# A change to a kernel

A Trainium2 kernel in raw Bass. Each change is traced through the code before it is run; then its result is given, and at the end why.

## The inputs

From the reference program:

~~~python
D_MODEL = 1024
BATCH = 1
SEQ = 512
DEPTH = 1
DEC_BATCH = 8
DEC_SEQ = 4
PAST_LEN = 1024
PAGE_SIZE = 128
EPS = 1e-6
SSD_HEAD_DIM = 64
SSD_INNER = D_MODEL
SSD_HEADS = SSD_INNER // SSD_HEAD_DIM
SSD_GROUPS = 4
SSD_HPG = SSD_HEADS // SSD_GROUPS
SSD_STATE = 128
SSD_CONV = 4
SSD_CHUNK = 128
SSD_CONV_DIM = SSD_INNER + 2 * SSD_GROUPS * SSD_STATE
ATT_HEADS = 8
ATT_HEAD_DIM = 128
ATT_KV_HEADS = 2
ATT_GROUP = ATT_HEADS // ATT_KV_HEADS
IDX_HEADS = 8
IDX_DIM = 64
TOPK_MAX = 256
Q_BLOCK = 128
N_BUCKETS = 32
MAX_DISTANCE = 128
SC_WIDTH = D_MODEL
SC_KERNEL = 3
N_EXPERT_GROUPS = 4
EXPERTS_PER_GROUP = 8
N_EXPERTS = N_EXPERT_GROUPS * EXPERTS_PER_GROUP
EXPERT_FF = 256
TOP_K_EXPERTS = 2
N_IN = sum(IN_SIZES)
kernel_name = "hybrid_ssd_dsa_shortconv_hmoe_step"
F32 = jnp.float32
~~~

The reference program's inputs, by name, type and shape:

~~~text
x_prompt: float32 [1, 512, 1024]
x_sample: float32 [8, 4, 1024]
c_prompt: float32 [1, 1024]
c_sample: float32 [8, 1024]
cache_k: float32 [1, 80, 128, 2, 128]
cache_v: float32 [1, 80, 128, 2, 128]
cache_kidx: float32 [1, 80, 128, 64]
state_ssm: float32 [1, 8, 16, 64, 128]
state_ssm_conv: float32 [1, 8, 3, 2048]
state_sc_conv: float32 [1, 8, 2, 1024]
page_table: int32 [8, 8]
ada_w: float32 [1, 1024, 6144]
ada_b: float32 [1, 6144]
norm1_w: float32 [1, 1024]
norm2_w: float32 [1, 1024]
w_in: float32 [1, 1024, 11352]
ssm_conv_w: float32 [1, 4, 2048]
ssm_conv_b: float32 [1, 2048]
ssm_dt_bias: float32 [1, 16]
ssm_a_log: float32 [1, 16]
ssm_d: float32 [1, 16]
ssm_norm_w: float32 [1, 1024]
sc_conv_w: float32 [1, 3, 1024]
rel_bias: float32 [32, 8]
w_out_ssm: float32 [1, 1024, 1024]
w_out_att: float32 [1, 1024, 1024]
w_out_sc: float32 [1, 1024, 1024]
w_o: float32 [1, 1024, 1024]
router_group_w: float32 [1, 1024, 4]
router_expert_w: float32 [1, 1024, 32]
exp_w_gate: float32 [1, 32, 1024, 256]
exp_w_up: float32 [1, 32, 1024, 256]
exp_w_down: float32 [1, 32, 256, 1024]
final_norm_w: float32 [1024]
~~~

## The kernel

This version passes the check below. Parts that the changes do not touch are left out, as marked.

~~~python
from collections import defaultdict
from contextlib import ExitStack
import numpy as np
import concourse.bass as bass
from concourse import mybir
F32 = mybir.dt.float32
I32 = mybir.dt.int32
U32 = mybir.dt.uint32
ACT = mybir.ActivationFunctionType
ALU = mybir.AluOpType
AX = mybir.AxisListType.X
P = 128
D = 1024
DC = D // P
SEQ = 512
QT = SEQ // P
NB, NS = 8, 4
NEW = NB * NS
NT = SEQ + NEW
HALF = NT // 2
NSEQ = 1 + NB
# ... lines 22 to 26 left out
H_ATT, DH, KV = 8, 128, 2
# ... lines 28 to 33 left out
K_SSD, K_SC = 4, 3
# ... lines 35 to 40 left out
NP = NE // 2
# ... lines 42 to 127 left out
        self.eng, self.sem, self.counts = eng, sem, counts
# ... lines 129 to 135 left out
    def at(self, start, *dims, parts=P, base=0):
        n = int(np.prod(dims))
        assert start + n <= self.size, (start, dims, self.size)
        v = self.t[base:base + parts, start:start + n]
        if len(dims) == 2:
            v = v.rearrange("p (a b) -> p a b", b=dims[1])
        if len(dims) == 3:
            v = v.rearrange("p (a b c) -> p a b c", b=dims[1], c=dims[2])
        return v
def build(nc, ins, outs):
    ctx = ExitStack()
    with ctx:
        in_use = []
        def sem(name):
            in_use.append(nc.alloc_semaphore(name=name))
            return in_use[-1]
# ... lines 152 to 159 left out
        A = Arena(ctx.enter_context(nc.sbuf_tensor("arena", [P, size], F32)), size)
# ... lines 161 to 168 left out
        def param(name, parts=P):
            at, w = PARAM_AT[name]
            return A.at(a_param + at, w, parts=parts)
        mods = A.at(take(48 * NSEQ), 48, NSEQ)
# ... lines 173 to 183 left out
        xT = A.at(a_x, DC, NT)
# ... lines 185 to 205 left out
        psum = ctx.enter_context(nc.psum_tensor("psum", [P, 8, 512], F32))
        pair = [psum[:, 2 * i:2 * i + 2, 0:HALF] for i in range(4)]
        QUARTERS = tuple((NEW * j, NEW) for j in range(4))
        QUARTER = NT // 4
# ... lines 210 to 283 left out
        def weight_sum(dve, n, sums, k, link, order=(0, 1)):
# ... lines 285 to 370 left out
        with nc.Block() as block:
            @block.sync
            def _(sp):
                first_params, first_consts = PARAM_AT["norm2"][0], CONST_AT["upto"][0]
                sp.dma_start(A.at(a_param, first_params), ins["params"][:, 0:first_params]).then_inc(s_par, 16)
                for n in range(4):
                    load_tile(sp, n)
                sp.dma_start(A.at(a_const, first_consts), ins["consts"][:, 0:first_consts]).then_inc(s_in, 16)
                for n in range(4, RING):
                    load_tile(sp, n)
                sp.dma_start(xT, ins["x"]).then_inc(s_x, 16)
                load_tiles(sp, RING, T_KI + 3)
                sp.dma_start(A.at(a_const + first_consts, CONST_W - first_consts),
                             ins["consts"][:, first_consts:CONST_W]).then_inc(s_in, 16)
                sp.dma_start(A.at(a_param + first_params, PARAM_W - first_params),
                             ins["params"][:, first_params:PARAM_W]).then_inc(s_in, 16)
                load_tiles(sp, T_KI + 3, T_KI + RING)
            @block.scalar
            def _(act):
# ... lines 390 to 392 left out
                def rows_out(g):
                    act.wait_ge(w_used, 4 * g + 4)
                    act.activation(mrow1[:, g * 512:g * 512 + 512], psum[:, ROWS_BANK[g], :],
                                   ACT.Copy).then_inc(s_mrow1, 1)
# ... lines 397 to 401 left out
                for c in range(DC):
                    act.activation(sqT[:, c, :], xT[:, c, :], ACT.Square).then_inc(s_sq, 1)
                act.wait_ge(s_ss, 1)
                act.activation(rstd, psum[:, 0, 0:QUARTER], ACT.Sqrt, bias=eps_col[:, 0:1],
                               scale=1.0 / D).then_inc(s_std, 1)
                rows_out(2)
                for c in range(DC):
# ... lines 409 to 412 left out
                    act.activation(hT[:, c, 0:SEQ], sqT[:, c, 0:SEQ], ACT.Identity,
                                   bias=mods[:, c, 0:1], scale=gain[:, 0, c, 0:1]).then_inc(s_h, 1)
            @block.tensor
            def _(pe):
                pe.wait_ge(s_csilu, 1)
                pe.wait_ge(s_pad, 1)
                def turn_rows(g):
                    pe.wait_ge(s_mrow1, g + 1)
                    for n in range(4 * g, 4 * g + 4):
                        mm = pe.matmul(psum[:, TURN_BANK[g], n * NSEQ:(n + 1) * NSEQ],
                                       lhsT=mrow1[:, n * P:n * P + P],
                                       rhs=const("stack")[:, 0:NSEQ], start=True, stop=True)
                    return mm
# ... lines 426 to 438 left out
                turn_rows(1).then_inc(s_modps, 1)
# ... lines 440 to 446 left out
                turn_rows(2).then_inc(s_modps, 1)
# ... lines 448 to 460 left out
                turn_rows(3).then_inc(s_modps, 1)
                first_tile(1, DC).then_inc(w_used, 1)
            @block.vector
            def _(dve):
                link = link_of(dve, v_link1)
                dve.memset(c_silu[:, :, NSEQ:32], 0.0).then_inc(s_pad, 1)
# ... lines 467 to 477 left out
                def x_normed(c):
                    dve.tensor_tensor(quarters(sqT[:, c, :]), quarters(xT[:, c, :]),
                                      psum[:, 0:4, 0:QUARTER], ALU.mult).then_inc(s_xn, 1)
# ... lines 481 to 504 left out
            def _(sp):
                sp.dma_start(page_tab[:], ins["page_table"]).then_inc(s_pt, 16)
                load_tiles(sp, T_KI + RING, T_Q)
                sp.wait_ge(s_ev2, 1)
                write(sp, outs["ki"], kiT[0:D_IDX, :])
                load_tiles(sp, T_Q, T_Z + RING)
                sp.wait_ge(s_took2, 7 * 3)
                write(sp, outs["k"], kT)
                sp.wait_ge(s_ev2, 4)
                write(sp, outs["v"][:, 0:4, :], v_tok[:, 0:4, :])
                write(sp, outs["v"][0:NEW, 4, :], v_tok[0:NEW, 4, :])
            @block.gpsimd
            def _(pool):
                pool.wait_ge(s_pt, 16)
                for a in range(2):
                  with pool.Fori(0, NB // 2) as b:
                    of_seq = [pool.value_load(page_tab[0:1, bass.ds(b * PAGES + (a * (NB // 2) * PAGES + j), 1)],
                                              min_val=0, max_val=POOL - 1) for j in range(PAGES)]
                    for j in range(PAGES):
                        pool.dma_start(
                            kidx[64 * a:64 * a + 64, bass.ds(b, 1), j * PAGE:(j + 1) * PAGE].rearrange(
                                "p a n -> p (a n)"),
                            ins["pages_i"][bass.ds(of_seq[j], 1)].rearrange("a p n -> (a p) n"),
                        ).then_inc(s_kidx, 16)
# ... lines 529 to 607 left out
            def _(act):
# ... lines 609 to 631 left out
                for k, (qt, h) in enumerate(IDX_UNITS):
# ... lines 633 to 636 left out
                    act.activation(rb[:, k % 2, 0:w], psum[:, 4 + k % 4, 0:w], ACT.Relu,
                                   scale=relu_scale).then_inc(s_relu, 1)
# ... lines 639 to 771 left out
            def _(sp):
                load_tiles(sp, T_Z + RING, T_SHORT + RING)
                sp.wait_ge(s_cgst, 8)
                write(sp, outs["sc_conv"], sc_state)
# ... lines 776 to 952 left out
            def _(act):
                def first_out(w):
# ... lines 955 to 958 left out
                    act.activation(parts_of(w)[0], bank3(w, 0), ACT.Copy).then_inc(s_first3, 1)
                def block_out(w):
                    act.wait_ge(s_prod3, 6 * w + 5)
                    row = rows_of(w)[0]
                    if w >= Z_FIRST:
                        if w == Z_FIRST + 2:
                            act.wait_ge(s_out, FIRST_OUTS)
                        act.activation(row[:, 0:HALF], bank3(w, 0), ACT.Copy).then_inc(s_first3, 1)
                    elif w < XB_FIRST:
# ... lines 968 to 972 left out
                        act.activation(row[:, 0:HALF], bank3(w, 0), ACT.Copy).then_inc(s_first3, 1)
                    else:
                        act.activation(row[:, 3:3 + HALF], bank3(w, 0), ACT.Copy).then_inc(s_first3, 1)
                def queries_spread():
                    act.wait_ge(s_qz0, 1)
                    for b in range(NB):
                        for kv in range(KV):
                            last = act.activation(
                                qz[:, kv, b, 16 * kv:16 * kv + 16].rearrange("p (g t) -> p g t", t=NS),
                                qT[:, GRP * kv:GRP * kv + GRP, SEQ + NS * b:SEQ + NS * b + NS], ACT.Copy,
                                scale=DH ** -0.5)
                    last.then_inc(s_qz, 1)
                def conv_first(j):
# ... lines 986 to 991 left out
                    act.activation(cacc[:, j % 2, :], xb[:, m, 0:LX], ACT.Identity,
                                   bias=param("conv_b")[:, m:m + 1],
                                   scale=param("conv_w").rearrange("p (m k) -> p m k", k=K_SSD)[:, m, 0:1]
# ... lines 995 to 999 left out
                for u in range(N_MAIN + 1):
# ... lines 1001 to 1003 left out
                    if u in (1, 2, 4):
# ... lines 1005 to 1009 left out
                        for a in range(2):
                            act.activation(rs[:, 2 * (kc % 2) + a, 0:w], psum[:, 4 + 2 * (kc > 0) + a, 0:w], ACT.Relu,
                                           scale=relu_scale).then_inc(s_srelu, 1)
                    k = u - A0
                    if 3 <= k < NU + 3:
                        qt, h = A_UNITS[k - 3]
                        act.wait_ge(s_pv, k - 2)
                        act.activation(qT[:, h, qt * P:qt * P + P], psum[:, 6, 0:P], ACT.Copy).then_inc(s_o, 1)
                    if 2 <= k < NU + 2:
# ... lines 1019 to 1022 left out
                        act.activation(pt4[:, 0:w], psum[:, 5, 0:w], ACT.Copy).then_inc(s_ptout, 1)
                    if u % 6 == 0 and u:
# ... lines 1025 to 1028 left out
                        act.activation(mrow, psum[:, 7, :], ACT.Copy).then_inc(s_mrow, 1)
                    if u % 2 == 0 and u < 2 * N_SEVEN:
                        first_out(u // 2)
                    if 1 <= k <= NU:
                        w = (A_UNITS[k - 1][0] + 1) * P
                        act.wait_ge(s_esum, k)
                        act.activation(sp4[:, (k - 1) % 3, 0:w], sp4[:, (k - 1) % 3, 0:w], ACT.Copy,
                                       scale=esum[:, k - 1:k]).then_inc(s_prob, 1)
# ... lines 1037 to 1261 left out
            def _(sp):
                sp.wait_ge(s_scd, 8)
                sp.wait_ge(w_used, pair_done(N_SEVEN - 2))
                pages_in(sp, 0)
                sp.wait_ge(s_out, outs_written[0])
            @block.gpsimd
            def _(pool):
                first = [page_numbers(pool, k, 0, 0) for k in range(2)]
                pool.wait_ge(s_scd, 8)
                for k in range(2):
                    pool.wait_ge(w_used, pair_done(N_SEVEN - 2 + k))
                    eight_pages(pool, k, 0, 0, first[k], s_kvs[k] if k else s_kv0)
                pages_in(pool, 1)
# ... lines 1275 to 1373 left out
            def _(act):
# ... lines 1375 to 1392 left out
                for a in range(2):
# ... lines 1394 to 1406 left out
                    else:
# ... lines 1408 to 1410 left out
                        act.activation(cs_rows, psum[:, 4, 0:P], ACT.Copy).then_inc(s_csout, 1)
# ... lines 1412 to 1417 left out
                    act.activation(ptn, psum[0:NEW, 6, 2 * P:3 * P], ACT.Copy).then_inc(s_stout, 1)
# ... lines 1419 to 1421 left out
                    act.activation(o5, psum[:, 6, 0:256], ACT.Copy).then_inc(s_o5, 1)
# ... lines 1423 to 1587 left out
        with nc.Block() as block:
# ... lines 1589 to 1644 left out
            def _(act):
# ... lines 1646 to 1652 left out
                for k, (i, g) in enumerate(C_UNITS):
# ... lines 1654 to 1666 left out
                    if g == 0:
                        act.wait_ge(s_t6b, i + 1)
                        act.activation(btok, psum[:, 0, :], ACT.Copy).then_inc(s_btok, 1)
# ... lines 1670 to 1679 left out
                for a in range(2):
                    act.activation(bm7[:, a, :], psum[:, 3, :], ACT.Copy,
                                   scale=const("quarter_seq")[:, a:a + 1]).then_inc(s_bm, 1)
# ... lines 1683 to 1954 left out
            def _(pool):
                pool.wait_ge(s_gp, 8)
                pool.wait_ge(s_new, NEW_CARRIED)
                pool.wait_ge(s_dec, 1)
                for a, gp in ROUNDS7:
                    for j in (2, 3):
                        st = part_of(a, gp, j).rearrange("p (h n) -> p h n", n=P_SSD)
                        pool.tensor_tensor(st, st, decays_of(a, gp, j), ALU.mult).then_inc(s_stdec, 1)
# ... lines 1963 to 2010 left out
            def _(sp):
                for b in range(NB):
                    sp.wait_ge(s_sud, 8 * (b // 4) + 4 + b % 4 + 1)
                    write(sp, outs["ssm_s"][:, b * D:(b + 1) * D], states[:, b, :])
            @block.sync
            def _(sp):
                sp.wait_ge(s_gy, 1)
                sp.dma_start(merged, short_dram.rearrange("m p n -> p m n")).then_inc(s_shin, 16)
                sp.wait_ge(s_out, outs_written[0])
                load_tiles(sp, T_MERGE + 2 * RING, T_END)
            @block.scalar
            def _(act):
                def sigmoid(e):
                    act.wait_ge(w_used, T_MERGE + 2 * (EARLY + e) + 2)
                    act.activation(halves(sg8[:, e % 2, :]), pairs_of(e)[1], ACT.Sigmoid).then_inc(s_sig, 1)
                act.wait_ge(s_b2ps, 1)
                act.activation(b2seq, psum[0:NSEQ, 2, 0:36], ACT.Copy).then_inc(s_b2seq, 1)
                act.wait_ge(s_ss8, 1)
                act.wait_ge(s_new, NEW_OFF)
                act.activation(rs8, psum[:, 0:2, 0:NT // 2], ACT.Sqrt, bias=eps_col[:, 0:1],
                               scale=1.0 / 256).then_inc(s_std8, 1)
                act.wait_ge(s_b2ps, 2)
                act.activation(b2[:, 0, :], psum[:, 3, 0:36], ACT.Copy)
                act.activation(b2[0:NEW, 1, :], psum[0:NEW, 3, 64:100], ACT.Copy).then_inc(s_b2, 1)
                for e in range(LATE):
                    sigmoid(e)
                for w in range(0, N_SEVEN, 2):
                    act.wait_ge(s_took, 7 * w + 7)
                    act.activation(sgw, sgw, ACT.Sigmoid).then_inc(s_sigw, 1)
            @block.tensor
            def _(pe):
# ... lines 2042 to 2046 left out
                def shift_logits():
                    pe.wait_ge(s_b2seq, 1)
                    pe.wait_ge(s_ad7, 2)
                    pe.matmul(psum[:, 3, 0:36], lhsT=const("ident", NSEQ)[:, 0:1].to_broadcast([NSEQ, P]), rhs=b2seq,
# ... lines 2051 to 2054 left out
                def group_sums():
                    for m in range(8):
                        g = m // 2
                        pe.wait_ge(s_sq8, m + 1)
                        for q in range(4):
                            mm = pe.matmul(psum[32 * q:32 * q + 32, g // 2, (g % 2) * QUARTER:(g % 2 + 1) * QUARTER],
                                           lhsT=const("ones")[:, 0:32], rhs=sq8[m][:, q * QUARTER:(q + 1) * QUARTER],
                                           start=(m % 2 == 0), stop=(m % 2 == 1))
                    mm.then_inc(s_ss8, 1)
                def spread_rstd(r):
# ... lines 2065 to 2069 left out
                    for q in range(4):
                        lo = 32 * q
                        mm = pe.matmul(psum[:, q, 0:2 * QUARTER],
# ... lines 2073 to 2122 left out
            def _(dve):
# ... lines 2124 to 2150 left out
                def normed(r):
                    dve.wait_ge(s_sp8, r + 1)
                    for m in range(4 * r, 4 * r + 4):
                        g = m // 2 % 2
                        dve.scalar_tensor_tensor(in_quarters(zT[:, m, :]), in_quarters(zT[:, m, :]),
                                                 param("ssm_norm")[:, m:m + 1],
                                                 psum[:, 0:4, g * QUARTER:(g + 1) * QUARTER],
# ... lines 2158 to 2198 left out
            def per_seq(cols):
                return cols[:, 1:NSEQ].unsqueeze(2).to_broadcast([P, NB, NS])
            (s_onehot, s_idx, s_gath, s_scat, s_rows, s_xps, s_xsb, s_gu, s_act, s_silu12, s_aps,
             s_asb) = (sem(n) for n in (
                "slot_onehot", "gather_index", "rows_gathered", "rows_scattered", "rows_cleared", "x_turned", "x_out", "gate_up", "act_ready", "silu_ready", "act_turned", "act_out"))
            s_tabi, s_rankdown = sem("table_index"), sem("ranks_lowered")
            s_wtab, v_link12 = sem("weights_out"), v_link6
            s_dn, s_yo, s_gath1, s_scat1, s_passed = (sem(n) for n in (
                "down_ready", "y_staged", "rows_gathered1", "rows_scattered1", "dma_may_start"))
            XG, LAG = 2, 3
            gath = (s_gath, s_gath1)
            a_w = a_xb + DC * NT + 2 * D
            W_BLK = 2 * D
            a_more = size - 2 * W_BLK
            blk = [A.at(at, W_BLK) for at in (
                *(a_q + W_BLK * i for i in range(4)), a_more, a_more + W_BLK, *(a_w + W_BLK * i for i in range(4)),
                a_ring + W_BLK, a_ring + 2 * W_BLK, a_ring, a_ring + 3 * W_BLK,
                a_w - 192 - 2 * W_BLK, a_w - 192 - W_BLK, a_h, a_h + W_BLK,
                a_w - 224 - 3 * W_BLK, a_w + 4 * W_BLK)]
# ... lines 2218 to 2249 left out
            xg_all = A.at(a_e, XG, D)
            xg = [xg_all[:, i, :] for i in range(XG)]
            xgT = A.at(a_e + 2048, DC * P)
            yst = A.at(a_e + 3072, D)
# ... lines 2254 to 2258 left out
            assert a_e + 7680 + 2 * NP == a_w - 192 - 2 * W_BLK and a_e + 5632 == a_w - 224 - 3 * W_BLK
            (s_sq11, s_ss11, s_std11, s_xs, s_xs7, s_xn, s_acc, s_hs11, s_rt, s_rl, s_ge, s_gi, s_pe2,
             s_pe2o) = (sem(n) for n in (
                "squares2", "square_sums2", "std2", "scaled_x", "scaled_x7", "scaled_new", "squares_added", "h2_sample",
                "router_logits", "router_logits_out", "group_exp", "group_args", "expert_exp", "expert_args"))
            s_row_ps, s_row_sb, s_rank, s_slot, s_tabps, s_tabw, s_round, s_pickw = (sem(n) for n in (
# ... lines 2265 to 2269 left out
            s_h2w = [sem(f"h2_written{i}") for i in range(3)]
            acc11 = A.at(a_e + 4 * NT, NT)
            sq11 = A.at(a_e + 5 * NT, 4, NT)
            assert a_e == a_free and a_free + 10 * NT <= a_xb and a_w + 8 * D == a_sums
            a_r11 = a_w + 8 * D
# ... lines 2275 to 2294 left out
            assert a_r11 == a_w + 4 * W_BLK and a_r11 + W_BLK <= a_r + 1520
# ... lines 2296 to 2309 left out
            assert 3 * P <= 2 * DC * NSEQ + DC * 32 and a_r + 2240 + 2 * NR * CAP <= a_more
# ... lines 2311 to 2318 left out
            def keep_busy(pe, bank, *widths):
                for n in widths:
                    pe.matmul(psum[:, bank, 0:n], lhsT=const("ident"), rhs=xT[:, 0, 0:n], start=True, stop=True)
            @block.sync
            def _(sp):
                sp.dma_start(xT, ins["x"]).then_inc(s_x10, 16)
# ... lines 2325 to 2358 left out
            def _(dve):
# ... lines 2360 to 2362 left out
                def residual(m, src):
                    gate, dst, new = mods[:, 16 + m, :], xT[:, m, 0:SEQ], xT[:, m, SEQ:NT]
                    dve.scalar_tensor_tensor(dst, src[:, 0:SEQ], gate[:, 0:1], dst, ALU.mult, ALU.add)
                    link(dve.tensor_tensor(by_seq(tmp), by_seq(src[:, SEQ:NT]), per_seq(gate), ALU.mult))
                    link(dve.tensor_tensor(new, new, tmp, ALU.add))
                    dve.sem_inc(s_res, 1)
                def scaled_new(a, b):
                    dve.tensor_tensor(new11[:, a:b].rearrange("p c (b t) -> p c b t", t=NS),
                                      xT[:, a:b, SEQ:NT].rearrange("p c (b t) -> p c b t", t=NS),
# ... lines 2372 to 2404 left out
            def _(act):
                act.activation(small[:, 0, 0:1], eps_col[:, 0:1], ACT.Sqrt)
                for c in range(DC):
# ... lines 2408 to 2410 left out
                    act.activation(sq11[:, c % 4, :], xT[:, c, :], ACT.Square).then_inc(s_sq11, 1)
                    if c < DC - 1:
                        act.activation(hT[:, c, 0:SEQ], xT[:, c, 0:SEQ], ACT.Identity,
                                       scale=gain[:, 1, c, 0:1]).then_inc(s_xs, 1)
                act.wait_ge(s_ss11, 1)
                for out, src in ((std11, psum[:, 1, 0:P]), (std_new, psum[:, 2, 0:NEW])):
                    act.activation(out, src, ACT.Sqrt, bias=eps_col[:, 0:1], scale=1.0 / D).then_inc(s_std11, 1)
                act.wait_ge(s_rl0, 1)
                act.activation(lgT[0:36, 0:256], psum[0:36, 0, 0:256], ACT.Copy).then_inc(s_lgt, 1)
                def rows_out(i):
                    m = P if i < 4 else NEW
                    act.wait_ge(s_row_ps, i + 1)
# ... lines 2423 to 2426 left out
                    if i < 4:
                        act.activation(out, src, ACT.Identity, scale=rcol[:, i:i + 1]).then_inc(s_row_sb, 1)
                    else:
                        act.activation(out, src, ACT.Copy).then_inc(s_row_sb, 1)
                    if i < 4 and i % 2:
                        act.wait_ge(s_row_sb, i + 1)
                        act.dma_start(h2_rows[(i - 1) * P:(i + 1) * P, :].rearrange("(i p) n -> p i n", p=P),
                                      rows11[:, i - 1:i + 1, :]).then_inc(s_h2w[i // 2], 16)
                    if i == 4:
                        act.wait_ge(s_row_sb, i + 1)
                        act.dma_start(h2_rows[SEQ:NT, :], row).then_inc(s_h2w[2], 16)
# ... lines 2438 to 2445 left out
            def _(pe):
# ... lines 2447 to 2476 left out
                def turn_rows(i):
                    m = P if i < 4 else NEW
                    if i >= 2:
                        pe.wait_ge(s_row_sb, i - 1)
                    if i == 4:
                        pe.wait_ge(s_hs11, 2)
                    b = 4 - 4 * (i % 2)
                    for c in range(DC):
                        mm = pe.transpose(psum[0:m, b + c // 4, (c % 4) * P:(c % 4) * P + P],
                                          hT[:, c, i * P:i * P + m], const("ident"))
                    mm.then_inc(s_row_ps, 1)
                for i in range(NR):
                    turn_rows(i)
# ... lines 2490 to 2551 left out
            def _(pool):
                for c in range(1, DC - 2):
                    pool.wait_ge(s_sq11, c + 1)
                    if c > 1:
                        pool.wait_ge(s_acc, c - 1)
                    pool.tensor_tensor(acc11, acc11 if c > 1 else sq11[:, 0, :], sq11[:, c % 4, :],
                                       ALU.add).then_inc(s_acc, 1)
                pool.wait_ge(s_res, DC)
                pool.wait_ge(s_sqsum, 1)
                pool.tensor_tensor(dshift, mods[:, 24:32, 1:NSEQ], mods[:, 24:32, 0:1].to_broadcast([P, DC, NB]),
                                   ALU.subtract).then_inc(p_link11, 1)
                pool.memset(xg_all, 0.0).then_inc(s_rows, 1)
                pool.wait_ge(s_rnew, 1)
                pool.wait_ge(s_rl0, 1)
                pool.tensor_tensor(new11, new11, std_new.unsqueeze(1).to_broadcast([P, DC, NEW]),
                                   ALU.mult).then_inc(s_hs11, 1)
                pool.wait_ge(s_hs11, 1)
                pool.wait_ge(p_link11, 1)
                by_token = new11.rearrange("p c (b t) -> p c b t", t=NS)
                pool.tensor_tensor(by_token, by_token, dshift.unsqueeze(3).to_broadcast([P, DC, NB, NS]),
                                   ALU.add).then_inc(s_hs11, 1)
            def last_pair(pe, half, a, b):
                for c in range(a, b):
                    pe.matmul(psum[:, 4 * half + c // 2, c % 2 * 256:c % 2 * 256 + 256],
                              lhsT=yst[:, c * P:c * P + P], rhs=slot_tok[:, 256 * half:256 * half + 256],
# ... lines 2577 to 2581 left out
            def _(sp):
# ... lines 2583 to 2598 left out
                with sp.Fori(0, trips) as r:
                    for at in range(BLOCKS):
                        if at == 0:
                            sp.wait_ge(s_room, 1)
                        if at == 6:
                            sp.wait_ge(s_room, 2)
                        if at in (10, 11):
                            sp.wait_ge(w_used, T_O + 2 * (at - 8))
# ... lines 2607 to 2614 stand in the diff
                        block_in(r, at)
            @block.gpsimd
            def _(pool):
                pool.sem_inc(s_round, 1)
                pool.sem_inc(s_xps, XG)
                last_token, last_row = pool.to_reg(NT - 1), pool.to_reg(2 * NT - 1)
                n_rounds = rounds(pool)
                for k in range(3):
                    pool.wait_ge(s_h2w[k], 16)
                with pool.Fori(0, n_rounds) as r:
                    pool.wait_ge(s_rows, 1)
                    for p in range(NP + LAG - 1):
                        k = p % XG
                        if p == LAG:
                            pool.wait_ge(s_yo, r * NP + 1)
                            pool.sem_inc(s_passed, 1)
                            pool.indirect_dma_start(
                                out=y_rows, out_offset=bass.IndirectOffsetOnAxis(tab_last, 0),
                                in_=yst, in_offset=None,
                                bounds_check=last_row, oob_is_err=False).then_inc(s_scat, 16)
                        if p < NP:
# ... lines 2636 to 2640 left out
                            pool.indirect_dma_start(
                                out=xg[k], out_offset=None, in_=h2_rows,
                                in_offset=bass.IndirectOffsetOnAxis(gat_i[:, p:p + 1], 0),
                                bounds_check=last_token, oob_is_err=False).then_inc(gath[k], 16)
                        if p >= LAG:
                            pool.wait_ge(s_yo, r * NP + (p - LAG + 2))
                            pool.sem_inc(s_passed, 1)
                            pool.indirect_dma_start(
                                out=y_rows, out_offset=bass.IndirectOffsetOnAxis(tab_i[:, p - LAG:p - LAG + 1], 0),
                                in_=yst, in_offset=None,
                                bounds_check=last_row, oob_is_err=False).then_inc(s_scat, 16)
                    pool.wait_ge(s_scat, r * (16 * NP) + 16 * NP)
                    pool.sem_inc(s_round, 1)
                pool.sem_inc(s_scattered, 1)
            @block.tensor
            def _(pe):
                def turn_x(r, p):
                    pe.wait_ge(gath[p % XG], r * (16 * NP // XG) + (p // XG * 16 + 16))
                    pe.wait_ge(s_xsb, r * NP + (p + 1))
                    for c in range(DC):
                        mm = pe.transpose(psum[:, c // 4, (c % 4) * P:(c % 4) * P + P],
                                          xg[p % XG][:, c * P:c * P + P], const("ident"))
# ... lines 2663 to 2752 left out
            def _(act):
                with act.Fori(0, rounds(act)) as r:
                    for p in range(NP):
                        k = p % 2
                        act.wait_ge(s_gu, r * (4 * NP) + (4 * p + 4 + LEAD))
                        act.activation(sil[:, k, :], psum[:, 2 + k, 0:FF], ACT.Silu).then_inc(s_silu12, 1)
                        act.wait_ge(s_aps, r * NP + (p + 1))
                        act.activation(actT[:, k, :], psum[:, 6, 0:2 * P], ACT.Copy).then_inc(s_asb, 1)
            @block.vector
            def _(dve):
                def mix(r, p):
                    k = p % 2
                    dve.wait_ge(s_silu12, r * NP + (p + 1))
                    dve.tensor_tensor(actb[:, k, :], sil[:, k, :], psum[:, 2 + k, FF:2 * FF],
                                      ALU.mult).then_inc(s_act, 1)
                def y_out(r, p):
                    dve.wait_ge(s_dn, r * (2 * NP) + (2 * p + 2 + LEAD))
                    dve.wait_ge(s_scat, r * (16 * NP) + (p + 1) * 16)
                    if p == 1:
                        dve.tensor_copy(tab_last, tab_i[:, NP - 1:NP])
                    dve.tensor_scalar(yst.rearrange("p (a n) -> p a n", n=512), psum[:, 4:6, :],
                                      wtab[:, p:p + 1], None, ALU.mult).then_inc(s_yo, 1)
                def last_y_out(r):
                    p = NP - 1
                    dve.wait_ge(s_scat, r * (16 * NP) + 16 * NP)
                    for h, out in ((0, s_yhalf), (1, s_yo)):
                        dve.wait_ge(s_dn, r * (2 * NP) + (2 * p + 1 + h + LEAD))
                        dve.tensor_scalar(yst[:, 512 * h:512 * h + 512], psum[:, 4 + h, :], wtab[:, p:p + 1], None,
                                          ALU.mult).then_inc(out, 1)
                def one_hot_slots():
                    for k in range(2):
# ... lines 2784 to 2786 left out
                def x_out(r, p):
                    dve.wait_ge(s_xps, r * NP + (p + XG + 1))
                    dve.tensor_tensor(xgT.rearrange("p (c n) -> p c n", n=P),
                                      psum[:, 0:2, :].rearrange("p a (c n) -> p (a c) n", n=P),
                                      mods[:, 24:32, 0:1].to_broadcast([P, DC, P]), ALU.add).then_inc(s_xsb, 1)
# ... lines 2792 to 2844 left out
                with dve.Fori(0, rounds(dve)) as r:
# ... lines 2846 to 2866 left out
                    last_y_out(r)
                    dve.wait_ge(s_round, r + 2)
                    places(r + 2)
# ... lines 2870 to 2884 stand in the diff
                lo, n, _ = PART[h]
                return ap[:, lo:lo + 4 * n].rearrange("p (q n) -> p q n", q=4)
            def turned(c, i):
# ... lines 2888 to 2892 left out
            def _(sp):
                sp.wait_ge(s_scattered, 1)
                for i in LOADED:
                    m = P if i < 4 else NEW
                    sp.dma_start(yr[0:m, i, :], y_rows[2 * i * P:2 * i * P + 2 * m, :].rearrange(
# ... lines 2898 to 2905 stand in the diff
            def _(pe):
                def part_sums(h, c):
# ... lines 2908 to 2914 stand in the diff
                    if c == DC - 1:
                        mm.then_inc(s_pe13, 1)
                def part_spread(h):
                    _, n, at = PART[h]
# ... lines 2919 to 2923 left out
                    mm.then_inc(s_pe13, 1)
                def last_pair_new():
                    for c in range(DC):
# ... lines 2927 to 2933 stand in the diff
                                       start=False, stop=(i % 2 == 1 or i == 4), is_transpose=True,
                                       skip_group_check=True)
                        if i == 3 and c % 2:
                            mm.then_inc(s_pe13, 1)
# ... lines 2938 to 2962 stand in the diff
                    act.activation(rq13[:, at:at + n], psum[:, SUMS[h], 0:n], ACT.Sqrt, bias=eps_col[:, 0:1],
                                   scale=1.0 / D).then_inc(s_std13, 1)
# ... lines 2965 to 2978 stand in the diff
                def rows_added(i):
                    m = P if i < 4 else NEW
                    dve.wait_ge(s_yrs[i], 16)
                    a, b = yr[0:m, i, 0:D], yr[0:m, i, D:2 * D]
# ... lines 2983 to 3024 stand in the diff
              w_o, router_group_w, router_expert_w, exp_w_gate, exp_w_up, exp_w_down, final_norm_w):
    f = lambda a: np.asarray(a)
    def cols(v):
# ... lines 3028 to 3059 left out
    part = {
        "ada_b": cols(f(ada_b)[0]), "norm1": cols(f(norm1_w)[0]), "norm2": cols(f(norm2_w)[0]),
        "final": cols(final_norm_w),
# ... lines 3063 to 3115 left out
~~~

## The check

Each version is built for the chip and then run in the instruction-level simulator with its race detector on. The run must end, and the outputs must be finite and agree with the reference within bounds. A version can fail by a data race, a semaphore race, a deadlock, NaN or inf, wrong values, a read of memory that it has not written, or a refusal by the build. The simulator fills memory that was never written with NaN and refuses most reads of bytes that still belong to an earlier tile. The race detector takes semaphore waits and drains, with what follows from them, as order. Queue order serves between TensorE's matmuls and transposes, except in the row-tile case below; on another engine it does not order a compute instruction's write after an earlier compute instruction's read, whatever the distance. It also counts as data races, when nothing orders them, two engines on one PSUM bank and 32-partition quadrant, reads included; two matmuls from different row tiles of one tiling mode into one bank and quadrant; and two Pool instructions in which different Q7 cores both read or both write the same 16 partitions, the cores being counted from each operand's start partition. A wait on an engine's compute instruction covers its earlier compute instructions. Most reads of SBUF or PSUM bytes last written under another tensor's name are refused, padding included.

## Change 1, to the kernel above

~~~diff
--- before.py
+++ after.py
@@ -2607,8 +2607,9 @@
                         if at == 12:
                             sp.wait_ge(w_used, T_END)
                         if at == 16:
-                            for k in range(3):
-                                sp.wait_ge(s_h2w[k], 16)
+                            sp.wait_ge(s_row_ps, NR)
+                        if at == 17:
+                            sp.wait_ge(gath[0], 16)
                         if at == 19:
                             sp.wait_ge(s_pickw, 1)
                             sp.reg_load(trips, all_counted)
@@ -2870,15 +2871,21 @@
                     weights(r + 2)
             s_yc, s_pe13, s_yres, s_sq13, s_std13, s_y13, s_r13 = (sem(n) for n in (
                 "y_rows_added", "tail_products_done", "y_residual", "squares3", "std3", "y_ready", "rstd3_ready"))
+            s_pool13, s_y13p = sem("pool_steps_of_tail"), sem("y_ready_of_pool")
+            YRES = {(0, c): c + 1 + (c >= 2) for c in range(DC)} | {(1, c): DC + 2 + c for c in range(DC)}
+            NEW_GATED = 3
             PE13_SUMS, PE13_SPREAD = (7, 9), (8, 10)
+            POOLS = (range(0, 4), range(6, DC))
+            STORED = ((0, 4, 2, 6), (0, 6, 2, 4))
             v_link13 = v_link6
             s_yrs = [sem(f"y_rows_loaded{i}") for i in range(NR)]
             yr = A.at(a_q, NR, 2 * D)
             sq13 = A.at(a_w, DC, NT)
             rq13 = A.at(a_w + DC * NT, QUARTER)
             tmp13 = A.at(a_w + DC * NT + QUARTER, DC, NEW)
-            LOADED = (0, 4, 1, 2, 3)
-            ADDED = (0, 4, 1, 2, 3)
+            rs13 = A.at(a_w + DC * NT + QUARTER + DC * NEW, 544)
+            LOADED = (0, 1, 4, 2, 3)
+            ADDED = (0, 1, 4, 2)
             PART = ((0, 64, 0), (256, 72, 64))
             SUMS = (1, 4)
             def part_quarters(ap, h):
@@ -2898,8 +2905,12 @@
                         "(p w) n -> p (w n)", w=2)).then_inc(s_yrs[i], 16)
                 for h in range(2):
                     lo, hi = PART[h][0], PART[h][0] + 4 * PART[h][1]
-                    for c in range(0, DC, 2):
-                        sp.wait_ge(s_y13, DC * h + c + 2)
+                    for c in STORED[h]:
+                        if c in POOLS[h]:
+                            sp.wait_ge(s_y13p, len(POOLS[0]) * h + POOLS[h].index(c) + 2)
+                        else:
+                            mine = [k for k in range(DC) if k not in POOLS[h]]
+                            sp.wait_ge(s_y13, (DC - len(POOLS[0])) * h + mine.index(c) + 2)
                         write(sp, outs["y"][:, c:c + 2, lo:hi], sq13[:, c:c + 2, lo:hi])
                 sp.wait_ge(s_out, outs_written[0])
             @block.tensor
@@ -2908,7 +2919,7 @@
                     lo, n, at = PART[h]
                     pe.wait_ge(s_sq13, DC * h + c + 1)
                     if c == 0:
-                        pe.wait_ge(s_yres, DC + 1 + 2 if h else 1 + 4)
+                        pe.wait_ge(s_yres, YRES[h, 1 + 2 * (1 - h)])
                     for q in range(4):
                         mm = pe.matmul(psum[32 * q:32 * q + 32, SUMS[h], 0:n], lhsT=const("ones")[:, 0:32],
                                        rhs=sq13[:, c, lo + q * n:lo + q * n + n], start=(c == 0), stop=(c == DC - 1))
@@ -2927,7 +2938,10 @@
                         pe.matmul(turned(c, 4), lhsT=yst[:, c * P:c * P + P], rhs=slot_tok[:, SEQ:NT],
                                   start=(c == 0), stop=False, skip_group_check=True)
                 def turn_rows(i):
-                    pe.wait_ge(s_yc, 1 + ADDED.index(i))
+                    if i == 3:
+                        pe.wait_ge(s_pool13, 1)
+                    else:
+                        pe.wait_ge(s_yc, 1 + ADDED.index(i))
                     m = P if i < 4 else NEW
                     for c in range(DC):
                         mm = pe.matmul(turned(c, i), lhsT=yr[0:m, i, c * P:c * P + P], rhs=const("ident", m)[:, 0:m],
@@ -2938,25 +2952,39 @@
                     if i in (1, 4):
                         mm.then_inc(s_pe13, 1)
                 last_pair(pe, 0, 4, DC)
+                turn_rows(0)
                 last_pair_new()
-                turn_rows(0)
+                turn_rows(1)
                 turn_rows(4)
-                turn_rows(1)
                 last_pair(pe, 1, 0, 4)
                 last_pair(pe, 1, 6, DC)
-                pe.wait_ge(s_yres, 1)
+                pe.wait_ge(s_yres, NEW_GATED)
                 last_pair(pe, 1, 4, 6)
                 turn_rows(2)
                 turn_rows(3)
                 for c in range(DC):
                     part_sums(0, c)
                 for c in range(DC):
-                    if c == 4:
+                    if c == 3:
                         part_spread(0)
                     part_sums(1, c)
                 part_spread(1)
+            xs13 = A.at(a_w + DC * NT + QUARTER + DC * NEW + NT, 4 * 256 + 2 * 288)
+            def scaled_x(h, c):
+                at, n = POOLS[h].index(c), 4 * PART[h][1]
+                return xs13[:, 1024 * h + n * at:1024 * h + n * at + n]
+            def spread_of(h):
+                lo, n, _ = PART[h]
+                return rs13[:, lo:lo + 4 * n].rearrange("p (q n) -> p q n", q=4)
             @block.scalar
             def _(act):
+                def scaled(h, chunks):
+                    for c in chunks:
+                        act.activation(scaled_x(h, c), xT[:, c, PART[h][0]:PART[h][0] + 4 * PART[h][1]], ACT.Identity,
+                                       scale=param("final")[:, c:c + 1])
+                def spread_out(h):
+                    act.wait_ge(s_pe13, PE13_SPREAD[h])
+                    act.activation(spread_of(h), psum[:, 4 * h:4 * h + 4, 0:PART[h][1]], ACT.Copy).then_inc(s_std13, 1)
                 def root(h):
                     _, n, at = PART[h]
                     act.wait_ge(s_pe13, PE13_SUMS[h])
@@ -2965,14 +2993,20 @@
                 act.wait_ge(s_scattered, 1)
                 act.activation(rq13[:, 0:1], eps_col[:, 0:1], ACT.Sqrt)
                 for c in range(DC):
-                    act.wait_ge(s_yres, 1 + c + 1)
+                    act.wait_ge(s_yres, YRES[0, c])
                     act.activation(sq13[:, c, 0:256], xT[:, c, 0:256], ACT.Square).then_inc(s_sq13, 1)
+                scaled(0, POOLS[0][:3])
+                root(0)
+                scaled(0, POOLS[0][3:])
+                act.wait_ge(s_pool13, 2)
                 for c in range(DC):
                     if c == 2:
-                        root(0)
-                    act.wait_ge(s_yres, DC + 1 + c + 1)
+                        spread_out(0)
+                    act.wait_ge(s_yres, YRES[1, c])
                     act.activation(sq13[:, c, 256:NT], xT[:, c, 256:NT], ACT.Square).then_inc(s_sq13, 1)
                 root(1)
+                scaled(1, POOLS[1])
+                spread_out(1)
             @block.vector
             def _(dve):
                 link = link_of(dve, v_link13)
@@ -2983,42 +3017,53 @@
                     dve.tensor_tensor(a, a, b, ALU.add).then_inc(s_yc, 1)
                 def residual(half, a, b):
                     for c in range(a, b):
-                        dve.wait_ge(s_pe13, 2 if half == 0 else 3 + c // 2)
+                        dve.wait_ge(s_pe13, 1 if half == 0 else 3 + c // 2)
                         dst = xT[:, c, 256 * half:256 * half + 256]
                         src = psum[:, 4 * half + c // 2, c % 2 * 256:c % 2 * 256 + 256]
                         dve.scalar_tensor_tensor(dst, src, mods[:, 40 + c, 0:1], dst, ALU.mult,
                                                  ALU.add).then_inc(s_yres, 1)
                 def inverse(h):
                     _, n, at = PART[h]
-                    dve.wait_ge(s_std13, h + 1)
+                    dve.wait_ge(s_std13, 2 * h + 1)
                     dve.reciprocal(rq13[:, at:at + n], rq13[:, at:at + n]).then_inc(s_r13, 1)
                 def final(h, a, b):
-                    _, n, at = PART[h]
-                    dve.wait_ge(s_pe13, PE13_SPREAD[h])
+                    dve.wait_ge(s_std13, 2 * h + 2)
                     for c in range(a, b):
-                        dve.scalar_tensor_tensor(part_quarters(sq13[:, c, :], h), part_quarters(xT[:, c, :], h),
-                                                 param("final")[:, c:c + 1], psum[:, 4 * h:4 * h + 4, 0:n],
-                                                 ALU.mult, ALU.mult).then_inc(s_y13, 1)
+                        if c not in POOLS[h]:
+                            dve.scalar_tensor_tensor(part_quarters(sq13[:, c, :], h), part_quarters(xT[:, c, :], h),
+                                                     param("final")[:, c:c + 1], psum[:, 4 * h:4 * h + 4, 0:PART[h][1]],
+                                                     ALU.mult, ALU.mult).then_inc(s_y13, 1)
                 rows_added(0)
+                rows_added(1)
                 rows_added(4)
-                rows_added(1)
-                dve.wait_ge(s_pe13, 1)
+                residual(0, 0, 2)
+                rows_added(2)
+                dve.wait_ge(s_pe13, 2)
                 by_token = lambda a: a.rearrange("p c (b t) -> p c b t", t=NS)
-                link(dve.tensor_tensor(
+                dve.tensor_tensor(
                     by_token(tmp13), psum[:, 6, 0:DC * NEW].rearrange("p (c b t) -> p c b t", b=NB, t=NS),
-                    mods[:, 40:48, 1:NSEQ].unsqueeze(3).to_broadcast([P, DC, NB, NS]), ALU.mult))
-                dve.tensor_tensor(xT[:, :, SEQ:NT], xT[:, :, SEQ:NT], tmp13, ALU.add).then_inc(s_yres, 1)
-                rows_added(2)
-                residual(0, 0, 3)
-                rows_added(3)
-                residual(0, 3, DC)
-                residual(1, 0, 5)
+                    mods[:, 40:48, 1:NSEQ].unsqueeze(3).to_broadcast([P, DC, NB, NS]), ALU.mult).then_inc(s_yres, 1)
+                residual(0, 2, DC)
+                residual(1, 0, 4)
                 inverse(0)
-                residual(1, 5, DC)
-                final(0, 0, 5)
+                residual(1, 4, DC)
+                final(0, 4, 6)
                 inverse(1)
-                final(0, 5, DC)
+                final(0, 6, DC)
                 final(1, 0, DC)
+            @block.gpsimd
+            def _(pool):
+                pool.wait_ge(s_yrs[3], 16)
+                a, b = yr[:, 3, 0:D], yr[:, 3, D:2 * D]
+                pool.tensor_tensor(a, a, b, ALU.add).then_inc(s_pool13, 1)
+                pool.wait_ge(s_yres, NEW_GATED)
+                pool.tensor_tensor(xT[:, :, SEQ:NT], xT[:, :, SEQ:NT], tmp13, ALU.add).then_inc(s_pool13, 1)
+                for h in range(2):
+                    pool.wait_ge(s_std13, 2 * h + 2)
+                    for c in POOLS[h]:
+                        pool.tensor_tensor(part_quarters(sq13[:, c, :], h),
+                                           scaled_x(h, c).rearrange("p (q n) -> p q n", q=4), spread_of(h),
+                                           ALU.mult).then_inc(s_y13p, 1)
 def inputs_of(x_prompt, x_sample, c_prompt, c_sample, cache_k, cache_v, cache_kidx, state_ssm, state_ssm_conv,
               state_sc_conv, page_table, ada_w, ada_b, norm1_w, norm2_w, w_in, ssm_conv_w, ssm_conv_b,
               ssm_dt_bias, ssm_a_log, ssm_d, ssm_norm_w, sc_conv_w, rel_bias, w_out_ssm, w_out_att, w_out_sc,
~~~

### Trace

1. The diff, hunk by hunk.
 - SP weight loop: at `at == 16` the three `s_h2w[k]` waits become `sp.wait_ge(s_row_ps, NR)`; `at == 17` gains `sp.wait_ge(gath[0], 16)`.
 - Names: new `s_pool13`, `s_y13p`, `YRES`, `NEW_GATED = 3`, `POOLS`, `STORED`, `rs13`; new `LOADED` and `ADDED` orders.
 - SP output: waits split between `s_y13p` and `s_y13`.
 - TensorE `part_sums`: bank wait uses `YRES`. `turn_rows(3)` waits on `s_pool13`.
 - TensorE order: `turn_rows` 0, 1, 4; the gate before `last_pair(pe, 1, 4, 6)` is `NEW_GATED`; `part_spread(0)` moves from `c == 4` to `c == 3`.
 - `xs13`: a new SBUF buffer after `rs13`; `scaled_x`, `spread_of`: slices of `xs13` and of `rs13`.
 - ScalarE: adds `scaled`, `spread_out`; `root(0)` moves ahead of the second loop, and `spread_out(0)` stands at `c == 2`.
 - VectorE: new order, fewer chunks in `final`, new `s_std13` counts.
 - Pool: a new block with the row-3 add, the new-token add and part of the final multiply.

2. SP weight loop. Does `s_row_ps` reach `NR`? TensorE runs `for i in range(NR): turn_rows(i)`, each ending `mm.then_inc(s_row_ps, 1)`, so the count becomes NR = 5. Blocks 16 and 17 are placed at `a_h` and `a_h + W_BLK`, and the transposes counted here read `hT`. For 17, `gath[0]` gets 16 from Pool's first gather, which itself follows `pool.wait_ge(s_h2w[k], 16)` for all k. The left-out lines before that gather cannot be checked; the printed lines show nothing that depends on block 17.

3. `s_yres` by hand. `residual(0, 0, 2)` gives 1 and 2; the `tmp13` product gives 3; `residual(0, 2, DC)` gives 4 to 9; `residual(1, 0, 4)` gives 10 to 13; `residual(1, 4, DC)` gives 14 to 17. `YRES[0, c]` = 1, 2, 4, 5, 6, 7, 8, 9, and `YRES[1, c]` = 10 to 17. Every entry agrees, and `NEW_GATED` is the product.

4. PSUM banks. `part_sums(0, 0)` writes bank 1, read by `residual` for half 0 at c = 2, 3; its wait is `YRES[0, 3]` = 5, the second of these. `part_sums(1, 0)` writes bank 4, read at half 1, c = 0, 1; its wait is `YRES[1, 1]` = 11. `last_pair(pe, 1, 4, 6)` writes bank 4 + 2 = 6, which the `tmp13` product reads, and it waits for 3. The three reuses are ordered.

5. `s_pe13` by hand. `turn_rows(1)` gives 1, `turn_rows(4)` 2, `turn_rows(3)` 3 to 6 (odd c), `part_sums(0, 7)` 7, `part_spread(0)` 8, `part_sums(1, 7)` 9, `part_spread(1)` 10. These match `PE13_SUMS` (7, 9) and `PE13_SPREAD` (8, 10). Half 0 of `residual` waits for 1, after rows 0 and 1; the product waits for 2; half 1 waits for `3 + c // 2`, 3 to 6.

6. Do rows and adds meet? VectorE adds 0, 1, 4, 2, so `s_yc` is 1, 2, 3, 4 in the order of `ADDED`. Row 3 is added by Pool after `s_yrs[3]`, raising `s_pool13` to 1, which `turn_rows(3)` waits for. Pool then waits for `s_yres` 3 and raises `s_pool13` to 2. Before `residual(0, 0, 2)` VectorE has added rows 0 and 1, all that `s_pe13` 1 needs. No cycle lies in this opening part.

7. First half of the tail. ScalarE's first loop needs `s_yres` up to 9, supplied by VectorE without help from it, and raises `s_sq13` to 8. `part_sums(0, c)` waits for `DC * 0 + c + 1`, 1 to 8. Then `s_pe13` reaches 7, and `root(0)` passes and gives `s_std13` 1. `inverse(0)` waits for `2 * 0 + 1` = 1, behind `residual(1, 0, 4)`, which needs only `s_pe13` 3 and 4. ScalarE next waits for `s_pool13` 2, already shown reachable.

8. Second half. The question is whether ScalarE's new wait for the spread can be met from where TensorE issues it. TensorE runs:
 `for c in range(DC):` / `if c == 3: part_spread(0)` / `part_sums(1, c)`.
 Its order is therefore sums(1, 0), sums(1, 1), sums(1, 2), spread(0), sums(1, 3). Each sum begins with `pe.wait_ge(s_sq13, DC * h + c + 1)`: 9, 10, 11 for c = 0, 1, 2.
 ScalarE's second loop is: `if c == 2: spread_out(0)`, then the wait on `YRES[1, c]`, then the Square with `.then_inc(s_sq13, 1)`.
 Trip 0 waits for `s_yres` 10 and raises `s_sq13` to 9. Trip 1 waits for 11 and raises it to 10. Trip 2 first calls `spread_out(0)`, which waits for `s_pe13` >= 8.

9. The values there. `s_pe13` is 7. Only `part_spread(0)` raises it to 8, and it stands behind `part_sums(1, 2)` on TensorE. That sum waits for `s_sq13` 11, and `s_sq13` is 10. The eleventh increment is the Square of trip 2, behind `spread_out(0)` on ScalarE. Could another instruction raise either count? `s_sq13` is raised only by the two Square loops. `s_pe13` is raised by the places in step 5, all on TensorE's queue; `part_sums(1, 7)`, the other possible eighth, is later still. The Trainium skill states that matmuls complete in program order and that ScalarE's queue is strict FIFO, and each engine follows its own instruction stream, so neither can go round its wait.
 In the earlier code the ScalarE call at `c == 2` was `root(0)`, which waited for 7, the sums of half 0 that precede the loop. Now the same position asks for 8. The cycle is closed: ScalarE waits for TensorE's spread, TensorE for ScalarE's eleventh square.

10. Who stalls with them? `final(0, ...)` waits for `s_std13` 2, which `spread_out(0)` would give, so VectorE stops there after `residual(1, 4, DC)`. Pool stops at the same `s_std13` 2, and SP at `s_y13p` for the first store. None feeds `s_sq13` or `s_pe13`.

11. Remaining places. Store counts: half 0 asks `s_y13p` 2 and 4, then `s_y13` 2 and 4; half 1 asks `s_y13` 6, 8, 10 and `s_y13p` 6, consistent with `POOLS`. Space: from `a_w`, 4352 + 136 + 256 + 544 + 1600 = 6888 words, below the `a_w + 8 * D` where `a_sums` starts. Pool's operands are all SBUF (`yr`, `xT`, `tmp13`, `rs13`, `xs13`, `sq13`), legal for an engine that cannot reach PSUM. ScalarE's second Squares read the columns Pool rewrites only after `s_pool13` 2.

12. Weighing. The waits on residuals, banks and rows hold in the printed lines, and the one unchecked place is the left-out code around the first gather. The cycle of step 9 is met on every schedule, since both counts are fixed at 7 and 10. The forecast is a run that stops with ScalarE and TensorE each waiting for the other before anything of `y` is stored.

Verdict before the run: it deadlocks (chance of passing: 3 in 100).

### Result

The version deadlocked.

~~~text
DeadlockException: Deadlock detected!
simulate(): machine quiescent with 68 timeline(s) still parked — deadlock:
  core 0 I-12772: parked on SemWait { wait: SyncWait { sync_type: semaphore, id: 249, ant_name: Some("y_ready_of_pool"), wait_mode: sem_ge_imm, wait_value: Some(2), wait_reg: None }, receive_overhead_ns: 0 }
  core 0 I-12909: parked on SemWait { wait: SyncWait { sync_type: semaphore, id: 244, ant_name: Some("squares3"), wait_mode: sem_ge_imm, wait_value: Some(11), wait_reg: None }, receive_overhead_ns: 29 }
  core 0 I-12980: parked on SemWait { wait: SyncWait { sync_type: semaphore, id: 242, ant_name: Some("tail_products_done"), wait_mode: sem_ge_imm, wait_value: Some(8), wait_reg: None }, receive_overhead_ns: 8 }
[cut]
~~~

## Trying a fix

Step 9 found this: TensorE is parked on `squares3` 11, ScalarE on `tail_products_done` 8. Step 10 explains SP's `y_ready_of_pool` 2. The rest is cut. `spread_out(0)` at `c == 2` set it off; moving it past the third Square supplies 11 and keeps `part_spread(0)` where the change put it.

~~~diff
--- before.py
+++ after.py
@@ -3001,5 +3001,5 @@
                 act.wait_ge(s_pool13, 2)
                 for c in range(DC):
-                    if c == 2:
+                    if c == 3:
                         spread_out(0)
                     act.wait_ge(s_yres, YRES[1, c])
~~~

Trip 2 now squares first, so `s_sq13` reaches 11 and TensorE can pass `part_sums(1, 2)` to `part_spread(0)`, which raises `s_pe13` to 8. `s_std13` keeps its order: 1 root, 2 spread, 3 root, 4 spread. `spread_out(1)` already follows all squares. No space or count changes. The remaining risk is a race or wrong values in the tail that the deadlock hid, since its last stores were never reached, and the unprinted waits of `part_spread`. Chance of passing: 88 in 100.

The patched version passed the check.

The run confirms that no other fault stood behind this one in the check; the patched version was not run on a chip. The patch cures the fault and removes no wait. It gives up the copy of the spread ahead of the third Square, so `s_std13` 2 comes one trip later. `part_spread(0)` moved to `c == 2` on TensorE is another place to mend, not tested here.

## Why change 1 failed

The rule comes from the code: an engine cannot pass its own wait, so a cycle is closed when each missing increment sits behind the other engine's wait. Before the change `root(0)` stood at ScalarE's `if c == 2:` and waited for 7, which `part_sums(0, 7)` supplies ahead of TensorE's second loop.

On a chip the engines run in parallel and meet only through semaphores, as the Trainium skill states, so the same cycle would hang there too (not run); its debugging page lists unsatisfiable waits as a cause of hangs.

The trace in hindsight. The forecast was right. Step 8 decided it by setting TensorE's issue order against ScalarE's trips, and step 9 closed the cycle. The message shows the two waited-for values; the counts of 7 and 10 come from the code.

Two details are false. Step 12 calls the left-out code around the first gather the one unchecked place, but the lines of `part_spread` that hold its wait and its operands are left out too. And step 11 has half 0 ask for `s_y13p` 2 and 4 and then for `s_y13` 2 and 4, but by `STORED[0]` = (0, 4, 2, 6) the two alternate: `s_y13p` 2, `s_y13` 2, `s_y13p` 4, `s_y13` 4. The values stand, and the verdict rests on neither detail. Recounted: the `YRES` entries, the `s_pe13` sequence 1 to 10, the bank waits 5 and 11, the store counts, and 6888 words against 8192.

Step 2 rested in part on left-out lines around the first gather, and said so. The patched version keeps those waits and passed, so the check found no fault in them. `part_spread`'s own wait is left out, but the value at which TensorE was parked is that of `part_sums(1, 2)`, which it issues earlier.

To carry over. When a wait for another engine's result is moved or added inside a loop that also feeds that engine, count how many increments the producer needs before it issues the result, and how many the waiting loop has given by that trip.
